# A change to a kernel

A Trainium2 kernel in Tile. Each change is traced through the code before it is run; then its result is given, and at the end why.

## The inputs

From the reference program:

~~~python
D_MODEL = 1024
BATCH = 1
SEQ = 256
DEPTH = 2
CTX_LEN = 256
GRID_W = 64
EPS = 1e-6
ROPE_BASE = 10000.0
Q_BLOCK = 128
MLA_HEADS = 8
MLA_Q_RANK = 384
MLA_KV_RANK = 256
MLA_NOPE = 64
MLA_ROPE = 32
MLA_V = 64
MLA_SCALE = (MLA_NOPE + MLA_ROPE) ** -0.5
GLA_HEADS = 4
GLA_DK = 64
GLA_DV = 128
GLA_GATE_RANK = 16
GLA_GATE_TAU = 16.0
GLA_CHUNK = 64
GLA_QK_W = GLA_HEADS * GLA_DK
GLA_V_W = GLA_HEADS * GLA_DV
NA_HEADS = 8
NA_HEAD_DIM = 64
NA_KH = 8
NA_KW = 16
NA_W = NA_HEADS * NA_HEAD_DIM
NA_SCALE = NA_HEAD_DIM ** -0.5
FFN_HIDDEN = ((8 * D_MODEL + 3 * 256 - 1) // (3 * 256)) * 256
N_BRANCH = 3
MLA_OUT_W = MLA_HEADS * MLA_V
A_SPLITS = (MLA_Q_RANK, MLA_KV_RANK, MLA_ROPE)
B_SPLITS = (GLA_QK_W, GLA_QK_W, GLA_V_W, GLA_V_W, GLA_GATE_RANK, GLA_GATE_RANK)
C_SPLITS = (NA_W, NA_W, NA_W)
GROUP_SPLITS = (sum(A_SPLITS), sum(B_SPLITS), sum(C_SPLITS), N_BRANCH * D_MODEL)
IN_WIDTH = sum(GROUP_SPLITS)
kernel_name = "hybrid_mla_gla_natten_adaln_trunk"
~~~

The reference program's inputs, by name, type and shape:

~~~text
x: float32 [1, 256, 1024]
c: float32 [1, 1024]
ctx: float32 [1, 256, 1024]
c_ctx: float32 [1024]
w_mod: float32 [2, 1024, 6144]
b_mod: float32 [2, 6144]
norm1_w: float32 [2, 1024]
w_in: float32 [2, 1024, 6848]
mla_q_norm_w: float32 [2, 384]
mla_kv_norm_w: float32 [2, 256]
mla_w_q_up: float32 [2, 384, 768]
mla_w_kv_up: float32 [2, 256, 1024]
gla_w_gate_f: float32 [2, 16, 256]
gla_b_gate_f: float32 [2, 256]
gla_w_gate_b: float32 [2, 16, 256]
gla_b_gate_b: float32 [2, 256]
gla_norm_w: float32 [2, 128]
na_rpb: float32 [2, 8, 15, 31]
w_a_o: float32 [2, 512, 1024]
w_b_o: float32 [2, 512, 1024]
w_c_o: float32 [2, 512, 1024]
w_out: float32 [2, 1024, 1024]
norm2_w: float32 [2, 1024]
w_ffn_in: float32 [2, 1024, 5632]
w_ffn_out: float32 [2, 2816, 1024]
final_norm_w: float32 [1024]
~~~

## The kernel

This version passes the check below. Parts that the changes do not touch are left out, as marked.

~~~python
from contextlib import ExitStack
import numpy as np
import concourse.bass as bass
import concourse.tile as tile
from concourse import mybir
from concourse._compat import with_exitstack
F32 = mybir.dt.float32
F32R = mybir.dt.float32r
I32 = mybir.dt.int32
U32 = mybir.dt.uint32
AF = mybir.ActivationFunctionType
ALU = mybir.AluOpType
AX = mybir.AxisListType
L = 2
D = 1024
KD = 8
NT = 512
EPS = 1e-6
MLA_SCALE = 96.0 ** -0.5
HID = 22
CAPS = {"s": 70, "raw": 3, "hi": 3, "lo": 3, "wm": 2, "sm": 24, "b": 8}
HORIZON = {"s": 30000.0, "b": 12000.0, "sm": 20000.0}
SWITCH = 3000.0
EARLY = 4
RAW = 3
FT0 = 6000.0
GROUPS = ((0, 8), (8, 15), (15, 22))
# ... lines 28 to 76 left out
def unit_size(u):
    kind, spec = u
    if kind == "misc":
        return 512
    if kind == "qup":
        return 768
    if kind in ("kup", "vup"):
        return 1024
    return sum(s[2] for s in spec)
class _View:
    def __init__(self, buf, p0, p1, cols, chain, dtype):
        self.buf, self.p0, self.p1, self.cols, self.chain, self.dtype = buf, p0, p1, cols, chain, dtype
    @property
    def shape(self):
        return [self.p1 - self.p0] + list(self.cols.shape)
    def __getitem__(self, idx):
        full = idx if isinstance(idx, tuple) else (idx,)
        p = full[0]
        a, b, _ = p.indices(self.p1 - self.p0)
        cols = self.cols[full[1:]] if len(full) > 1 else self.cols
        return _View(self.buf, self.p0 + a, self.p0 + b, np.asarray(cols), self.chain + (("i", idx),), self.dtype)
    def bitcast(self, dt):
        return _View(self.buf, self.p0, self.p1, self.cols, self.chain + (("b", dt),), dt)
    def rearrange(self, pattern, **kw):
        if pattern == "p a b -> p (a b)":
            cols = self.cols.reshape(-1)
        elif pattern == "p (c s) -> p c s":
            cols = self.cols.reshape(-1, kw["s"])
        else:
            raise ValueError(pattern)
        return _View(self.buf, self.p0, self.p1, cols, self.chain + (("r", pattern, kw),), self.dtype)
    def real(self):
        ap = self.buf.real
        for c in self.chain:
            if c[0] == "i":
                ap = ap[c[1]]
            elif c[0] == "b":
                ap = ap.bitcast(c[1])
            else:
                ap = ap.rearrange(c[1], **c[2])
        return ap
    def region(self):
        c = self.cols
        if self.buf.space == "psum":
            return (0, 128, 0, 1 << 30, None)
        lo, hi = int(c.min()), int(c.max()) + 1
        return (self.p0, self.p1, lo, hi, None if hi - lo == c.size else frozenset(c.reshape(-1).tolist()))
def _meets(a, b):
    if a[1] <= b[0] or b[1] <= a[0] or a[3] <= b[2] or b[3] <= a[2]:
        return False
    if a[4] is None and b[4] is None:
        return True
    sa = a[4] if a[4] is not None else range(a[2], a[3])
    sb = b[4] if b[4] is not None else range(b[2], b[3])
    if a[4] is None:
        return any(x in sa for x in sb)
    return any(x in sb for x in sa) if b[4] is None else not sa.isdisjoint(sb)
class _Buf:
    def __init__(self, tag, shape, dtype, name, space):
        self.tag, self.shape, self.dtype, self.name, self.space = tag, shape, dtype, name, space
        self.reads, self.writes, self.first, self.real, self.slot = [], [], None, None, None
        self.left = 0
        self.used = {}
# ... lines 140 to 142 left out
    def __init__(self, plan, eng):
        self.plan, self.eng = plan, eng
    def __getattr__(self, name):
        return lambda *a, **k: self.plan.record(self.eng, name, a, k)
TABLE = {AF.Exp: 0, AF.Tanh: 0, AF.Ln: 5, AF.Silu: 18}
SEM = {("pe", "pe"): 0.0, ("act", "act"): 130.0, ("dve", "dve"): 125.0, ("act", "dve"): 140.0, ("dve", "act"): 140.0,
       ("pe", "act"): 210.0, ("pe", "dve"): 210.0, ("act", "pe"): 230.0, ("dve", "pe"): 230.0}
class _Plan:
    def __init__(self, caps, horizon):
        self.ops, self.caps, self.horizon = [], caps, horizon
        self.tensor, self.vector, self.scalar, self.sync = (_Engine(self, e) for e in ("pe", "dve", "act", "sp"))
        self.bufs, self.pinned, self.last_pe, self.lead = [], False, None, set()
    def tile(self, tag, shape, dtype, name, space="sbuf"):
        b = _Buf(tag, shape, dtype, name, space)
        self.bufs.append(b)
        n = 1
        for s in shape[1:]:
            n *= s
        return _View(b, 0, shape[0], np.arange(n).reshape(shape[1:]), (), dtype)
    def record(self, eng, name, args, kw):
# ... lines 163 to 178 left out
        w = [v for v in w if isinstance(v, _View)]
        if name == "copy_predicated" or (name == "matmul" and not kw.get("start", True)):
            r.append(w[0])
        deps = set()
# ... lines 183 to 229 left out
    def price(eng, name, w, r, kw):
# ... lines 231 to 244 left out
        if eng == "act":
            c = (50 if psum else 95) + 0.833 * n
            for k in ("bias", "scale"):
                c += 93 if isinstance(kw.get(k), _View) else 0
            return c + (90 if "accum_out" in kw else 0), 0
# ... lines 250 to 256 left out
    def schedule(self):
        ops = self.ops
        n = len(ops)
        for o in ops:
            o.succ, o.ndeps, o.ready, o.end, o.seen = [], len(o.deps), 0.0, None, False
            o.banks = [b for b in o.bufs if b.space == "psum"] if o.eng != "pe" else []
        for o in ops:
# ... lines 264 to 323 left out
        def fits(o, t):
            for b in o.bufs:
                if b.slot is not None:
                    continue
                if b.tag in self.horizon and o.due + lag - t > self.horizon[b.tag]:
                    return False
                have = sum(1 for x in slots[b.tag] if x[2] is None and x[0] <= t)
                rank = 0
# ... lines 332 to 337 left out
                if have <= rank:
                    return False
            return True
        while done < n:
            e = min((x for x in free if cand[x]), key=lambda x: wake.get(x, free[x]))
# ... lines 343 to 426 left out
            if e == "pe":
                o.seen = True
                while pe_at < len(pe_order) and pe_order[pe_at].seen:
                    pe_at += 1
# ... lines 431 to 434 left out
    def emit(self, nc, tc, sb, ps):
        order = self.schedule()
        eng = {"pe": nc.tensor, "dve": nc.vector, "act": nc.scalar, "sp": nc.sync}
        def real(v):
            return v.real() if isinstance(v, _View) else v
        with tc.manual_schedule():
            for o in order:
                for b in o.allocs:
                    pool = ps if b.space == "psum" else sb
                    b.real = pool.tile(b.shape, b.dtype, tag=f"{b.tag}{b.slot[1]}", name=b.name, bufs=1)
                getattr(eng[o.eng], o.name)(*[real(a) for a in o.args], **{k: real(v) for k, v in o.kw.items()})
@with_exitstack
def tile_trunk(ctx: ExitStack, tc: tile.TileContext, xin, wst, wm0, wmt, cbc_in, ct_in, cols_in, fin_in,
               glan_in, gw_in, nab_in, const_in, out):
    nc = _Plan(CAPS, HORIZON)
    def const_tile(shape, dt, tag, name):
        return nc.tile(tag, shape, dt, name)
    def slab(name, dt=F32, shape=None):
        return nc.tile("s", shape or [128, 512], dt, name)
    def wtile(tag, name, dt=F32, shape=None):
        return nc.tile(tag, shape or [128, 1024], dt, name)
    def small(name):
        return nc.tile("sm", [128, 8], F32, name)
    def bank(name, shape=None):
        return nc.tile("b", shape or [128, 512], F32, name, "psum")
    if True:
        units = [layer_units(l) for l in range(L)]
        base = [0, len(units[0])]
        stream = []
        for l in range(L):
            for i, u in enumerate(units[l]):
                stream.append((base[l] + i, unit_size(u)))
                n_out0 = len(u[1]) if u[1] else 0
        def find(l, kind):
            return [i for i, u in enumerate(units[l]) if u[0] == kind]
        seq = []
        outs = find(0, "out")
        last_f2 = find(0, "f2")[-8:]
        for i, u in enumerate(units[0]):
            seq.append((i, unit_size(u)))
            if i == outs[-1]:
                seq += [(j, unit_size(units[0][j])) for j in outs]
            if i == last_f2[-1]:
                seq += [(j, unit_size(units[0][j])) for j in last_f2]
        for i, u in enumerate(units[1]):
            seq.append((base[1] + i, unit_size(u)))
        state = {"pos": 0}
        def take(n_units=1):
            r = []
            for i in range(state["pos"], state["pos"] + n_units):
                idx, n = seq[i]
                raw = wtile("raw", f"raw{i}")
                nc.sync.dma_start(raw[:, :n], wst[idx, :, :n])
                hi = wtile("hi", f"hi{i}", F32R)
                lo = wtile("lo", f"lo{i}", F32R)
                split_to(hi[:, :n], lo[:, :n], raw[:, :n])
                r.append((hi, lo))
            state["pos"] += n_units
            return r if n_units > 1 else r[0]
        const = const_tile([128, 2050], F32, "const", "const")
        ident = const[:, 0:128]
        ones = const[:, 128:256]
        tri = (const[:, 256:384], const[:, 384:512])
        cosT = const[:, 512:768]
        sinT = const[:, 768:1024]
        gmask = (const[:, 1024:1536].bitcast(U32), const[:, 1536:2048].bitcast(U32))
        ct = const_tile([128, 8, 2], F32, "ct", "ct")
        h = []
        for k in range(KD):
            t = slab(f"x{k}")
            nc.sync.dma_start(t, xin[k])
            h.append(t)
        cols = []
        for l in range(L):
            t = const_tile([128, 69], F32, f"cols{l}", f"cols{l}")
            cols.append(t)
        fin = const_tile([128, 8], F32, "fin", "fin")
        cbc = const_tile([128, 2, 1024], F32, "cbc", "cbc")
        zc = const_tile([128, 3], F32, "zc", "zc")
        nc.vector.memset(zc[:, 0:1], 0.0)
        nc.vector.memset(zc[:, 1:2], 1.0)
        zero, one = zc[:, 0:1], zc[:, 1:2]
        warm = slab("warm")
        nc.vector.memset(warm, 0.0)
        wps = bank("warm", [128, 512])
        for _ in range(3):
            nc.tensor.matmul(wps, warm[:, 0:128], warm, start=True, stop=True)
        nc.scalar.activation(zc[:, 2:3], zero, AF.Silu, bias=zero)
        md = [const_tile([128, 2, 48], F32, f"md{l}", f"md{l}") for l in range(L)]
        Acol = [const_tile([128, 2, 16], F32, f"ac{l}", f"ac{l}") for l in range(L)]
        gh = [const_tile([128, 2, 8], F32, f"gh{l}", f"gh{l}") for l in range(L)]
        def mod_finish(l, chunk, vs=(0, 1)):
            s = slice(8 * chunk, 8 * chunk + 8)
            for v in vs:
                nc.vector.tensor_tensor(out=md[l][:, v, s], in0=md[l][:, v, s], in1=cols[l][:, 21 + 8 * chunk : 29 + 8 * chunk], op=ALU.add)
                if chunk in (1, 4):
                    w = 0 if chunk == 1 else 1
                    nc.vector.scalar_tensor_tensor(out=Acol[l][:, v, 8 * w : 8 * w + 8], in0=md[l][:, v, s], scalar=1.0,
                                                   in1=cols[l][:, 8 * w : 8 * w + 8], op0=ALU.add, op1=ALU.mult)
                if chunk == 2:
                    nc.vector.tensor_scalar(out=gh[l][:, v], in0=md[l][:, v, s], scalar1=0.5, scalar2=None, op0=ALU.mult)
        junk = const_tile([128, 1024], mybir.dt.bfloat16, "junk", "junk")
        def mod_jobs(l, chunks, vs):
            jobs = []
            tiles = {}
            def load(m):
                t = wtile("wm", f"wm{l}_{m}")
                nc.sync.dma_start(t, wmt[l, m])
                tiles[m] = t
            ms = [8 * c + i for c in chunks for i in range(8)]
            def job(i):
                def run():
                    if i == 0:
                        load(ms[0])
                    if i + 1 < len(ms):
                        load(ms[i + 1])
                    m = ms[i]
                    t = tiles.pop(m)
                    for v in vs:
                        nc.vector.scalar_tensor_tensor(out=junk, in0=t, scalar=1.0, in1=cbc[:, v], op0=ALU.mult, op1=ALU.mult,
                                                             accum_out=md[l][:, v, m : m + 1])
                    if m % 8 == 7:
                        mod_finish(l, m // 8, vs)
                return run
            return [job(i) for i in range(len(ms))]
        def drive(mains, filler=None, ftotal=1.0, mods=(), head=0.0):
# ... lines 561 to 564 left out
            for _, g in mains:
                for c in g():
                    done += c
                    while filler is not None and fdone < ftotal * (done - head) / (total - head):
# ... lines 569 to 571 left out
                        else:
                            fdone += f
                    nc.pinned = True
                    while mi < nm and mi < nm * done / total:
                        mods[mi]()
                        mi += 1
                    nc.pinned = False
            if filler is not None:
                for _ in filler:
                    pass
            while mi < nm:
                mods[mi]()
                mi += 1
        def gemm(ps, lhs, rhs, ks, width):
            n = len(ks)
            c = 0
            for i, k in enumerate(ks):
                lh, ll = lhs(k)
                rh, rl = rhs(k)
                nc.tensor.matmul(ps, lh, rh, start=(i == 0), stop=False)
                nc.tensor.matmul(ps, lh, rl, start=False, stop=False)
                nc.tensor.matmul(ps, ll, rh, start=False, stop=(i == n - 1))
                c += 3 * max(107, width * 0.42)
                if i % 2 == 1 and i < n - 1:
                    yield c
                    c = 0
            yield c
        def split_to(hi, lo, src):
            nc.scalar.copy(hi, src)
            nc.vector.tensor_tensor(out=lo, in0=src, in1=hi.bitcast(F32), op=ALU.subtract)
        def rsqrt(src, scale, n, name):
            v = small(name + "v")[:, :n]
            a = small(name + "a")[:, :n]
            b = small(name + "b")[:, :n]
            y = small(name + "y")[:, :n]
            nc.vector.tensor_scalar(out=v, in0=src, scalar1=scale, scalar2=EPS, op0=ALU.mult, op1=ALU.add)
            nc.vector.tensor_scalar(out=y.bitcast(I32), in0=v.bitcast(I32), scalar1=-0.5, scalar2=float(0x5F3759DF), op0=ALU.mult, op1=ALU.add)
            for _ in range(3):
                nc.vector.tensor_tensor(out=a, in0=y, in1=y, op=ALU.mult)
                nc.vector.scalar_tensor_tensor(out=b, in0=a, scalar=-0.5, in1=v, op0=ALU.mult, op1=ALU.mult)
                nc.vector.scalar_tensor_tensor(out=y, in0=b, scalar=1.5, in1=y, op0=ALU.add, op1=ALU.mult)
            return y
        def rstd(accs, n, scale, name):
            ps = bank(name + "p", [128, 512])
            for j in range(n // 128):
                for i, a in enumerate(accs):
                    nc.tensor.matmul(ps[:, j : j + 1], a[:, 128 * j : 128 * j + 128], one, start=(i == 0), stop=(i == len(accs) - 1))
            return rsqrt(ps[:, : n // 128], scale, n // 128, name)
        def spread(y, n, name):
            dg = slab(name + "d")
            for j in range(n // 128):
                nc.vector.tensor_scalar(out=dg[:, 128 * j : 128 * j + 128], in0=ident, scalar1=y[:, j : j + 1], scalar2=None, op0=ALU.mult)
            bc = bank(name + "b", [128, 512])
            nc.tensor.matmul(bc[:, :n], ones, dg[:, :n], start=True, stop=True)
            return bc
        def rstd_bc(accs, n, scale, name, res):
            y = rstd(accs, n, scale, name)
            yield 900
            res.append(spread(y, n, name))
            yield 900
        def square_acc(accs, src, i, n, name, apart=True):
            t = slab(name)[:, : src.shape[-1]]
            nc.scalar.activation(t, src, AF.Square, bias=zero)
            if 0 < i < n - 1 or (i == n - 1 and not apart):
                nc.vector.tensor_tensor(out=accs[0], in0=accs[0], in1=t, op=ALU.add)
            else:
                accs.append(t)
        def norm_mod(l, which, v, c0, n, acc, hs, uh, ul, name, res=None):
            res = [] if res is None else res
            yield from rstd_bc(acc, n, 1.0 / D, name, res)
            bc = res[0]
            sh0 = 0 if which == 0 else 24
            for k in range(KD):
                t = slab(f"{name}t{k}")[:, :n]
                hi, lo, sh = uh[k][:, c0 : c0 + n], ul[k][:, c0 : c0 + n], md[l][:, v, sh0 + k : sh0 + k + 1]
                nc.vector.scalar_tensor_tensor(out=t, in0=hs[k][:, c0 : c0 + n], scalar=Acol[l][:, v, 8 * which + k : 8 * which + k + 1],
                                               in1=bc[:, :n], op0=ALU.mult, op1=ALU.mult)
                nc.scalar.activation(hi, t, AF.Identity, bias=sh)
                nc.vector.scalar_tensor_tensor(out=lo, in0=t, scalar=sh, in1=hi.bitcast(F32), op0=ALU.add, op1=ALU.subtract)
            yield 100
        def softmax_items(lat_only, S_fn, V, heads, bias_fn, fin_fn, name):
            items = [(hp, s, q, e) for hp in range(heads // 2) for s in range(1 if lat_only else 2) for q in range(2) for e in range(2)]
            P, PT = {}, {}
            def st_S(it):
                hp, s, q, e = it
                hh = 2 * hp + e
                nk = 512 if s == 0 else 256
                k0 = 0 if s == 0 else 256
                ps = bank(f"{name}s{hh}_{s}_{q}", [128, 512])
                S_fn(ps[:, :nk], hh, 256 * s + 128 * q, k0, nk)
                if s == 0 and bias_fn is not None:
                    bias_fn(ps, hh, q)
                m = small("m")
                nc.vector.tensor_reduce(out=m[:, 1:2], in_=ps[:, :nk], op=ALU.max, axis=AX.X, negate=True)
                p = slab(f"{name}p{hh}_{s}_{q}")
                nc.scalar.activation(p[:, :nk], ps[:, :nk], AF.Exp, bias=m[:, 1:2], accum_out=m[:, 2:3])
# ... lines 668 to 671 left out
            def st_T(it):
                hp, s, q, e = it
                n = 4 if s == 0 else 2
                p = P.pop(it)
                if q == 0:
                    PT[hp, s, e] = [slab(f"{name}pt{hp}_{s}_{e}_{a}", shape=[128, 2, 256]) for a in range(n // 2)]
                ps = bank(f"{name}t{hp}_{s}_{q}_{e}", [128, 4, 128])
                for k in range(n):
                    nc.tensor.transpose(ps[:, k], p[:, 128 * k : 128 * k + 128], ident)
                for a in range(n // 2):
                    nc.scalar.copy(PT[hp, s, e][a][:, :, 128 * q : 128 * q + 128], ps[:, 2 * a : 2 * a + 2])
                return 107 * n
# ... lines 684 to 710 left out
        NF = 5
        wrow, fr, fw, rraw = {}, {}, {}, {}
        homes = ["raw", "raw", "raw", "hi", "hi", "hi", "lo", "lo", "lo", "raw", "raw", "raw", "hi", "hi", "wm", "wm"]
        def load_rows(chunk, m):
            for half in range(2):
                t = wtile(homes.pop(0), f"wmr{chunk}{m}{half}", shape=[128, 4, 256])
                nc.sync.dma_start(t, wm0[chunk, m, half])
                wrow[chunk, m, half] = t
        def load_first(q):
            for p in range(3):
                t = slab(f"fr{p}{q}", shape=[128, 2, 256])
                for i in range(2 * p, min(2 * p + 2, NF)):
                    nc.sync.dma_start(t[:, i % 2], wst[i, :, 256 * q : 256 * q + 256])
                fr[p, q] = t
        def split_first(q):
            for p in range(3):
                n = min(2, NF - 2 * p)
                hi, lo = slab("fh", F32R, [128, 2, 256]), slab("fl", F32R, [128, 2, 256])
                split_to(hi[:, :n], lo[:, :n], fr[p, q][:, :n])
                fw[p, q] = (hi, lo)
        def row_sums(sets):
            ps = bank("mr")
            for i, (chunk, m) in enumerate(sets):
                for half in range(2):
                    w = wrow.pop((chunk, m, half))
                    for j in range(4):
                        nc.tensor.matmul(ps[32 * j : 32 * j + 32, 256 * i : 256 * i + 256], ctp[:, 4 * half + j], w[:, j], start=(half == 0), stop=(half == 1))
            row = slab("mrow")
            nc.scalar.copy(row[:, : 256 * len(sets)], ps[:, : 256 * len(sets)])
            return row
        def row_cols(sets, row):
            pt = bank("mt", [128, 4, 2])
            c = cols[0]
            for i in range(2 * len(sets)):
                nc.tensor.matmul(pt[:, i], row[:, 128 * i : 128 * i + 128], sel, start=True, stop=True)
            for i in range(2 * len(sets)):
                chunk, m = sets[i // 2]
                k = 2 * m + i % 2
                if chunk:
                    nc.vector.tensor_scalar(out=md[0][:, :, 8 + k], in0=pt[:, i], scalar1=c[:, 29 + k : 30 + k], scalar2=None, op0=ALU.add)
                    nc.vector.tensor_scalar(out=Acol[0][:, :, k], in0=md[0][:, :, 8 + k], scalar1=1.0, scalar2=c[:, k : k + 1], op0=ALU.add, op1=ALU.mult)
                else:
                    nc.vector.tensor_scalar(out=shp[:, k, 0:2], in0=pt[:, i], scalar1=c[:, 21 + k : 22 + k], scalar2=None, op0=ALU.add)
        def raw_u(k):
            a, b = slab(f"xh{k}", F32R), slab(f"xl{k}", F32R)
            for v in range(2):
                cv = slice(256 * v, 256 * v + 256)
                nc.scalar.activation(a[:, cv], h[k][:, cv], AF.Identity, bias=zero, scale=Acol[0][:, v, k : k + 1])
                nc.vector.scalar_tensor_tensor(out=b[:, cv], in0=h[k][:, cv], scalar=Acol[0][:, v, k : k + 1], in1=a[:, cv].bitcast(F32),
                                               op0=ALU.mult, op1=ALU.subtract)
            rraw[k] = (a, b)
        uh = [slab(f"uh0_{k}", F32R) for k in range(KD)]
        ul = [slab(f"ul0_{k}", F32R) for k in range(KD)]
        def final_u(k):
            for v in range(2):
                cv, s = slice(256 * v, 256 * v + 256), shp[:, k, v : v + 1]
                t = slab(f"n0t{k}")[:, :256]
                nc.vector.scalar_tensor_tensor(out=t, in0=h[k][:, cv], scalar=Acol[0][:, v, k : k + 1], in1=bcs[:, cv], op0=ALU.mult, op1=ALU.mult)
                nc.scalar.activation(uh[k][:, cv], t, AF.Identity, bias=s)
                nc.vector.scalar_tensor_tensor(out=ul[k][:, cv], in0=t, scalar=s, in1=uh[k][:, cv].bitcast(F32), op0=ALU.add, op1=ALU.subtract)
        nc.pinned = True
        nc.sync.dma_start(ct, ct_in)
        nc.sync.dma_start(const[:, 0:256], const_in[:, 0:256])
        nc.sync.dma_start(cols[0], cols_in[0])
        nc.pinned = False
        load_rows(1, 0)
        load_first(0)
        ctp = slab("ctp", shape=[128, 8, 32])
        nc.vector.memset(ctp, 0.0)
        shp = slab("shp", shape=[128, 8, 32])
        nc.vector.memset(shp, 0.0)
        nc.scalar.activation(ctp[:, :, 0:2], ct, AF.Silu, bias=zero)
        sel = small("sel")[:, 0:2]
        nc.vector.tensor_tensor(out=sel, in0=ident[:, 0:2], in1=ident[:, 32:34], op=ALU.add)
        for i in (64, 96):
            nc.vector.tensor_tensor(out=sel, in0=sel, in1=ident[:, i : i + 2], op=ALU.add)
        for m in range(1, 4):
            load_rows(1, m)
            load_first(m)
        for m in range(4):
            load_rows(0, m)
        def warm_up(n):
            for _ in range(n):
                nc.tensor.matmul(wps, warm[:, 0:128], warm, start=True, stop=True)
        row_cols([(1, 0)], row_sums([(1, 0)]))
        warm_up(2)
        zps = [bank(f"zf{i}") for i in range(NF)]
        plan = {0: [(1, 1)], 2: [(1, 2), (1, 3)], 4: [(0, 0), (0, 1)], 6: [(0, 2), (0, 3)]}
        accs = []
        for k in range(KD):
            square_acc(accs, h[k], k, KD, f"sq0_{k}")
        for k in range(KD):
            if k % 2 == 0:
                split_first(k // 2)
            raw_u(k)
            ws = [[x[:, i % 2, 128 * (k % 2) : 128 * (k % 2) + 128] for x in fw[i // 2, k // 2]] for i in range(NF)]
            for i in range(NF):
                nc.tensor.matmul(zps[i], ws[i][0], rraw[k][0], start=(k == 0), stop=False)
                nc.tensor.matmul(zps[i], ws[i][1], rraw[k][0], start=False, stop=False)
            if k in plan:
                row = row_sums(plan[k])
            if k == 3:
                y = rstd(accs, 512, 1.0 / D, "n0")
            if k == 7:
                pb = [bank("zb"), bank("zb")]
                for p in range(3):
                    n = min(2, NF - 2 * p)
                    o = pb[p // 2][:, 256 * (p % 2) : 256 * (p % 2) + 128 * n]
                    for r in range(2):
                        for j in range(4):
                            kk = 4 * r + j
# ... lines 822 to 826 left out
            for i in range(NF):
                nc.tensor.matmul(zps[i], ws[i][0], rraw[k][1], start=False, stop=(k == KD - 1))
            if k in plan:
                row_cols(plan[k], row)
            if k == 4:
                bc = spread(y, 512, "n0")
                bcs = slab("n0s")
                nc.scalar.copy(bcs, bc)
            if k == 6:
                for kk in range(4):
# ... lines 837 to 840 left out
        for i in range(NF):
            nc.tensor.matmul(pt[:, i], rows[i // 4][:, 128 * (i % 4) : 128 * (i % 4) + 128], sel, start=True, stop=True)
        zb = slab("zbc", shape=[128, NF, 2])
        nc.vector.tensor_copy(zb, pt)
        zts = []
        for i in range(NF):
            t = slab("zt0")
            nc.vector.tensor_tensor(out=t, in0=zps[i], in1=bcs, op=ALU.mult)
            for v in range(2):
                cv = slice(256 * v, 256 * v + 256)
                nc.vector.tensor_scalar(out=t[:, cv], in0=t[:, cv], scalar1=zb[:, i, v : v + 1], scalar2=None, op0=ALU.add)
            zts.append(t)
# ... lines 853 to 857 left out
        for i in range(4):
            nc.sync.dma_start(cbc[:, i // 2, 512 * (i % 2) : 512 * (i % 2) + 512], cbc_in[i : i + 1].partition_broadcast(128))
        nc.pinned = True
        nc.scalar.activation(cbc[:, 0], cbc[:, 0], AF.Silu, bias=zero)
        nc.scalar.activation(cbc[:, 1], cbc[:, 1], AF.Silu, bias=zero)
        nc.pinned = False
        nc.sync.dma_start(const[:, 256:2050], const_in[:, 256:2050])
        nc.sync.dma_start(fin, fin_in)
        h = None
        pre = None
        for l in range(L):
            last = l == L - 1
            NQ = 256 if last else 512
            nq = NQ // 128
            gw = const_tile([128, 512], F32R, "gw", f"gw{l}")
            gwr = slab("gwr")
            nc.sync.dma_start(gwr[0:98], gw_in[l])
            nc.scalar.copy(gw[0:98], gwr[0:98])
            nc.vector.tensor_scalar(out=gwr[64:98], in0=gwr[64:98], scalar1=const[64:98, 2048:2049], scalar2=None, op0=ALU.mult)
            nc.vector.scalar_tensor_tensor(out=gw[64:98], in0=gw[64:98].bitcast(F32), scalar=const[64:98, 2049:2050], in1=gwr[64:98],
                                           op0=ALU.mult, op1=ALU.add)
            gn = const_tile([128, 128], F32, "gn", f"gn{l}")
            nc.sync.dma_start(gn, glan_in[l])
            cl = cols[l]
            def fm(n, evac, nk=8, hi=uh, lo=ul, cols_n=128):
                def g():
                    w = take()
                    ps = bank("z")
                    yield from gemm(ps[:cols_n, :n], lambda k: (w[0][:, cols_n * k : cols_n * (k + 1)], w[1][:, cols_n * k : cols_n * (k + 1)]),
                                    lambda k: (hi[k][:, :n], lo[k][:, :n]), range(nk), n)
                    evac(ps)
                return (nk * 3 * max(107, n * 0.42), g)
            def tm(ntok, evac):
                def g():
                    w = take(2)
                    for t in range(ntok):
                        ps = bank("zt")
                        yield from gemm(ps[:, :256], lambda k: (uh[k][:, 128 * t : 128 * t + 128], ul[k][:, 128 * t : 128 * t + 128]),
                                        lambda k: (w[k // 4][0][:, 256 * (k % 4) : 256 * (k % 4) + 256], w[k // 4][1][:, 256 * (k % 4) : 256 * (k % 4) + 256]),
                                        range(8), 256)
                        evac(t, ps)
                return (ntok * 24 * 109, g)
            qf, kf = [], []
            accq, acck = [], []
            def ev_qd(i):
                def e(ps):
                    square_acc(accq, ps[:, :NQ], i, 3, f"sqq{i}", False)
                    t = slab(f"qf{i}")
                    nc.scalar.activation(t[:, :NQ], ps[:, :NQ], AF.Identity, bias=zero, scale=cl[:, 16 + i : 17 + i])
                    qf.append(t)
                return e
            def ev_kd(i):
                def e(ps):
                    square_acc(acck, ps, i, 2, f"sqk{i}", False)
                    t = slab(f"kf{i}")
                    nc.scalar.activation(t, ps, AF.Identity, bias=zero, scale=cl[:, 19 + i : 20 + i])
                    kf.append(t)
                return e
            lra = slab("lra", F32R)
            kr = slab("kr", F32R)
            def rope(x, r, n):
                sw = slab("ropesw")
                nc.vector.stream_shuffle(out=sw[r, :256], in_=x[r, :256], mask=[(i + 16) % 32 for i in range(32)])
                nc.vector.tensor_tensor(out=x[r, :256], in0=x[r, :256], in1=cosT[r], op=ALU.mult)
                nc.vector.tensor_tensor(out=sw[r, :256], in0=sw[r, :256], in1=sinT[r], op=ALU.mult)
                nc.vector.tensor_tensor(out=x[r, :256], in0=x[r, :256], in1=sw[r, :256], op=ALU.add)
            def ev_misc(ps):
                nc.scalar.copy(lra[0:32], ps[0:32])
                nc.vector.tensor_tensor(out=lra[32:64], in0=ps[0:32], in1=lra[0:32].bitcast(F32), op=ALU.subtract)
                nc.scalar.copy(lra[64:96], lra[0:32].bitcast(F32))
                nc.scalar.activation(lra[96:98], const[96:98, 1024:1536], AF.Identity, bias=one[96:98], scale=0.0)
                x = slab("krx")
                nc.vector.tensor_copy(x[0:32], ps[32:64])
                rope(x, slice(0, 32), 512)
                nc.scalar.copy(kr[0:32], x[0:32])
                nc.scalar.copy(kr[32:64], kr[0:32].bitcast(F32))
                nc.vector.tensor_tensor(out=kr[64:96], in0=x[0:32], in1=kr[0:32].bitcast(F32), op=ALU.subtract)
                nc.scalar.copy(kr[96:128], kr[64:96].bitcast(F32))
            nk2, nq2, nkl = [], [], []
            up, dn = slice(0, 64), slice(64, 128)
            def ev_nk(ps):
                for r, z in ((up, dn), (dn, up)):
                    t, lo = slab("nkh", F32R), slab("nkl", F32R)
                    nc.scalar.copy(t[r], ps[r])
                    nc.vector.tensor_tensor(out=lo[r], in0=ps[r], in1=t[r].bitcast(F32), op=ALU.subtract)
                    nc.scalar.copy(t[z], t[r].bitcast(F32))
                    nc.vector.tensor_copy(lo[z], lo[r].bitcast(F32))
                    nk2.append(t)
                    nkl.append(lo)
            def ev_nq(ps):
                for r, z in ((up, dn), (dn, up)):
                    t = slab("nq", F32R)
                    nc.scalar.activation(t[r, :NQ], ps[r, :NQ], AF.Copy, scale=0.125)
                    nc.vector.scalar_tensor_tensor(out=t[z, :NQ], in0=ps[r, :NQ], scalar=0.125, in1=t[r, :NQ].bitcast(F32),
                                                   op0=ALU.mult, op1=ALU.subtract)
                    nq2.append(t)
            gates = {}
            def ev_gate(key):
                def e(ps):
                    t = slab("gt")
                    nc.scalar.activation(t[:, :NQ], ps[:, :NQ], AF.Tanh, bias=zero, scale=0.5)
                    gates[key] = t
                return e
# ... lines 961 to 986 left out
            def per_head(d, hh, name):
                if last and hh % 2:
                    d[hh] = d[hh - 1][0], NQ
                else:
                    d[hh] = slab(name, F32R), 0
                t, o = d[hh]
                return lambda r: t[r, o : o + NQ]
            def qup():
# ... lines 995 to 998 left out
                for i, (kind, h0) in enumerate(tiles):
# ... lines 1000 to 1005 left out
                    if kind == "n":
                        for j, (r, z) in enumerate(((up, dn), (dn, up))):
                            t = per_head(q2, h0 + j, "q2")
                            nc.scalar.activation(t(r), ps[r, :NQ], AF.Copy, scale=MLA_SCALE)
                            nc.vector.scalar_tensor_tensor(out=t(z), in0=ps[r, :NQ], scalar=MLA_SCALE, in1=t(r).bitcast(F32),
                                                           op0=ALU.mult, op1=ALU.subtract)
                    else:
                        x, xh, xl = slab("qrx"), slab("qrh", F32R), slab("qrl", F32R)
                        nc.scalar.activation(x[:, :NQ], ps[:, :NQ], AF.Copy, scale=MLA_SCALE)
                        rope(x, slice(0, 128), NQ)
                        split_to(xh[:, :NQ], xl[:, :NQ], x[:, :NQ])
                        for j in range(4):
                            t = per_head(qr, h0 + j, "qr")
                            b = slice(32 * j, 32 * j + 32)
                            nc.vector.tensor_copy(t(slice(0, 32)), xh[b, :NQ].bitcast(F32))
                            nc.vector.tensor_copy(t(slice(32, 64)), xl[b, :NQ].bitcast(F32))
                            nc.scalar.copy(t(slice(64, 96)), xh[b, :NQ].bitcast(F32))
                            nc.scalar.copy(t(slice(96, 128)), xl[b, :NQ].bitcast(F32))
            def kup():
                w = take()
                for i in range(4):
                    ps = bank("ku")
                    yield from gemm(ps, lambda k: (w[0][:, 256 * i + 128 * k : 256 * i + 128 * k + 128], w[1][:, 256 * i + 128 * k : 256 * i + 128 * k + 128]),
                                    lambda k: kn[k], range(2), 512)
                    for j, (r, z) in enumerate(((up, dn), (dn, up))):
                        t, lo = k2[2 * i + j], kl[2 * i + j] = slab("k2", F32R), slab("kl", F32R)
                        nc.scalar.copy(t[r], ps[r])
                        nc.vector.tensor_tensor(out=lo[r], in0=ps[r], in1=t[r].bitcast(F32), op=ALU.subtract)
                        nc.scalar.copy(t[z], t[r].bitcast(F32))
                        nc.vector.tensor_copy(lo[z], lo[r].bitcast(F32))
            def vup():
                w = take()
                for t in range(4):
                    ps = bank("vu")
                    yield from gemm(ps, lambda k: (kn[k][0][:, 128 * t : 128 * t + 128], kn[k][1][:, 128 * t : 128 * t + 128]),
                                    lambda k: (w[0][:, 512 * k : 512 * k + 512], w[1][:, 512 * k : 512 * k + 512]), range(2), 512)
                    v = slab(f"vm{t}")
                    nc.scalar.copy(v, ps)
                    vm.append(v)
            drive([(11700, qup), (5200, kup), (5200, vup)])
            yA = ([None] * 4, [None] * 4)
            def mla_S(ps, hh, q0, k0, nkk):
                (t, o), (tr, _) = q2[hh], qr[hh]
                c, kc = slice(o + q0, o + q0 + 128), slice(k0, k0 + nkk)
                nc.tensor.matmul(ps, t[:, c], k2[hh][:, kc], start=True, stop=False)
                nc.tensor.matmul(ps, t[:, c], kl[hh][:, kc], start=False, stop=False)
                nc.tensor.matmul(ps, tr[:, c], kr[:, kc], start=False, stop=True)
            nv = [None] * 4
            gv = [None] * 4
            gs = [None] * 4
            qq, kk = [None] * 4, [None] * 4
            def ev_v(dst, g):
                def e(t, ps):
                    if dst[t] is None:
                        dst[t] = slab("tv")
                    nc.scalar.copy(dst[t][:, 256 * g : 256 * g + 256], ps[:, :256])
                return e
            def ev_g(g):
                def e(t, ps):
                    if gs[t] is None:
                        gs[t] = slab(f"gs{t}")
                    th = slab("gth")
                    d = gs[t][:, 256 * g : 256 * g + 256]
                    nc.scalar.activation(th[:, :256], ps[:, :256], AF.Tanh, bias=zero, scale=0.5)
                    nc.vector.scalar_tensor_tensor(out=d, in0=th[:, :256], scalar=1.0, in1=ps[:, :256], op0=ALU.add, op1=ALU.mult)
                    for j in range(2):
                        dj = gs[t][:, 256 * g + 128 * j : 256 * g + 128 * j + 128]
                        nc.vector.tensor_tensor(out=dj, in0=dj, in1=gn, op=ALU.mult)
                return e
            def ev_dup(dst, i, n, scale):
                def e(ps):
                    for j in range(2):
                        t = slab("gqk")
                        src = ps[64 * j : 64 * j + 64, :n]
                        if scale == 1.0:
                            nc.scalar.copy(t[0:64, :n], src)
                            nc.vector.tensor_copy(t[64:128, :n], src)
                        else:
                            nc.scalar.activation(t[0:64, :n], src, AF.Copy, scale=scale)
                            nc.vector.tensor_scalar(out=t[64:128, :n], in0=src, scalar1=scale, scalar2=None, op0=ALU.mult)
                        dst[2 * i + j] = t
                return e
            def gla_decays():
                las, sp = [], []
                for t in range(4):
                    ps = bank("gz", [128, 512])
                    nc.tensor.matmul(ps, lra[0:98, 128 * t : 128 * t + 128], gw[0:98], start=True, stop=True)
                    a = slab("gab")
                    la = slab("gla")
                    nc.scalar.activation(a, ps, AF.Abs, bias=zero)
                    nc.vector.tensor_scalar(out=la, in0=ps, scalar1=0.0, scalar2=None, op0=ALU.min)
                    nc.scalar.activation(a, a, AF.Exp, bias=zero, scale=-1.0)
                    las.append(la)
                    sp.append(a)
                    yield 860
                for la, a in zip(las, sp):
                    nc.scalar.activation(a, a, AF.Ln, bias=one)
                    nc.vector.tensor_tensor(out=la, in0=la, in1=a, op=ALU.subtract)
                yield las
            dec = const_tile([128, 4, 8], F32, "dec", f"dec{l}")
            def gla_prep(las):
                for hh in range(4):
                    if hh % 2 == 0:
                        pc = [bank("gc", [128, 512]) for _ in range(2)]
                        for j in range(2):
                            for t in range(4):
                                for d in range(2):
                                    nc.tensor.matmul(pc[j][64 * d : 64 * d + 64, 128 * t : 128 * t + 128],
                                                     las[t][:, 128 * (hh + j) + 64 * d : 128 * (hh + j) + 64 * d + 64], tri[d], start=True, stop=True)
                    ps = pc[hh % 2]
                    ec, ei = slab("gec"), slab("gei")
                    nc.scalar.activation(ec, ps, AF.Exp, bias=zero)
                    nc.scalar.activation(ei, ps, AF.Exp, bias=zero, scale=-1.0)
                    ecv = ec.rearrange("p (c s) -> p c s", s=64)
                    nc.vector.tensor_copy(dec[0:64, hh], ecv[0:64, :, 63])
# ... lines 1121 to 1124 left out
            def fin_A(i, ps, w):
                yA[0][i], yA[1][i] = slab("yah", F32R), slab("yal", F32R)
                split_to(yA[0][i][:, :w], yA[1][i][:, :w], ps)
            def fill1():
                yield from softmax_items(last, mla_S, vm, 8, None, fin_A, "ma")
# ... lines 1130 to 1167 left out
            def na_S(ps, hh, q0, k0, nkk):
                nc.tensor.matmul(ps, nq2[hh][:, q0 : q0 + 128], nk2[hh][:, k0 : k0 + nkk], start=True, stop=False)
                nc.tensor.matmul(ps, nq2[hh][:, q0 : q0 + 128], nkl[hh][:, k0 : k0 + nkk], start=False, stop=True)
            def na_load(hh):
                t = slab(f"nab{hh}", shape=[128, 2, 256])
                nc.sync.dma_start(t, nab_in[l, hh])
                nbias[hh] = t
            def na_bias(ps, hh, q):
                if hh == 0 and q == 0:
                    na_load(0)
                if q == 0 and hh + 1 < 8:
                    na_load(hh + 1)
                nc.vector.tensor_tensor(out=ps[:, :256], in0=ps[:, :256], in1=nbias[hh][:, q], op=ALU.add)
            def fin_C(i, ps, w):
                yCf[i] = slab("ycf")
                nc.scalar.copy(yCf[i][:, :w], ps)
            def fill2():
                yield from softmax_items(last, na_S, nv, 8, na_bias, fin_C, "na")
# ... lines 1186 to 1302 left out
            def split_C():
                for i in range(4):
                    yC[0][i], yC[1][i] = slab("ych", F32R), slab("ycl", F32R)
                    split_to(yC[0][i][:, :NQ], yC[1][i][:, :NQ], yCf[i][:, :NQ])
                    yCf[i] = None
                yield 1
# ... lines 1309 to 1320 left out
            def resid(n, ps, c0, w, col, acc, nm):
                nc.vector.scalar_tensor_tensor(out=h[n][:, c0 : c0 + w], in0=ps, scalar=col, in1=h[n][:, c0 : c0 + w], op0=ALU.mult, op1=ALU.add)
                if acc is not None:
                    square_acc(acc, h[n][:, c0 : c0 + w], n, KD, nm, last or c0 > 0)
            def wout(v, acc):
                c0 = 256 * v
                def mk(n):
                    def g():
                        w = take()
                        ps = bank("wo")
                        yield from gemm(ps[:, :256], lambda k: (w[0][:, 128 * k : 128 * k + 128], w[1][:, 128 * k : 128 * k + 128]),
                                        lambda k: (mh[k][:, c0 : c0 + 256], ml[k][:, c0 : c0 + 256]), range(8), 256)
                        resid(n, ps[:, :256], c0, 256, gh[l][:, v, n : n + 1], acc, "n2sq")
                        if last:
                            raw_mod(n)
                    return g
# ... lines 1337 to 1340 left out
            def raw_mod(k):
                a, sh = Acol[l][:, 0, 8 + k : 9 + k], md[l][:, 0, 24 + k : 26 + k]
                nc.scalar.activation(rh[k][:, 256:258], sh, AF.Identity, bias=zero)
                nc.vector.tensor_tensor(out=rl[k][:, 256:258], in0=sh, in1=rh[k][:, 256:258].bitcast(F32), op=ALU.subtract)
                nc.scalar.activation(rh[k][:, :256], h[k][:, :256], AF.Identity, bias=zero, scale=a)
                nc.vector.scalar_tensor_tensor(out=rl[k][:, :256], in0=h[k][:, :256], scalar=a, in1=rh[k][:, :256].bitcast(F32),
                                               op0=ALU.mult, op1=ALU.subtract)
# ... lines 1348 to 1357 left out
            def ffn_gemm(ws, ps, c0, w, raw):
                ah, al = (rh, rl) if raw else (uh, ul)
                return gemm(ps[:, c0 : c0 + w], lambda k: (ws[0][:, 128 * k : 128 * k + 128], ws[1][:, 128 * k : 128 * k + 128]),
                            lambda k: (ah[k][:, c0 : c0 + w], al[k][:, c0 : c0 + w]), range(8), w)
# ... lines 1362 to 1378 left out
            def ffn_in_tile(j):
                def g():
                    wg, wu = take(2)
                    pgt, pu = bank("fg"), bank("fu")
                    raw = last and j < RAW
                    for ww, ps in ((wg, pgt), (wu, pu)):
                        yield from ffn_gemm(ww, ps, 0, 258 if raw else NQ, raw)
                    ffn_hidden(j, pgt, pu, raw)
                return (48 * max(107, NQ * 0.42), g)
# ... lines 1388 to 1402 left out
            def ffn_in_first():
                def g():
                    ws = list(take(2)) + [take()]
                    ps = [bank(n) for n in ("fg", "fu", "fg")]
                    for c0 in (0, 256):
                        for i in range(3):
                            yield from ffn_gemm(ws[i], ps[i], c0, 256, False)
                    ffn_hidden(0, ps[0], ps[1], False)
                    wu, pu = take(), bank("fu")
                    yield from ffn_gemm(wu, pu, 0, 512, False)
                    ffn_hidden(1, ps[2], pu, False)
                return (96 * 215, g)
            def ffn_out_tile(gi, n, c0, w, acc):
                j0, j1 = GROUPS[gi]
                def g():
                    wt = take()
                    ps = bank("fo")
                    yield from gemm(ps[:, c0 : c0 + w], lambda j: (wt[0][:, 128 * (j - j0) : 128 * (j - j0) + 128], wt[1][:, 128 * (j - j0) : 128 * (j - j0) + 128]),
                                    lambda j: (hid[j][0][:, c0 : c0 + w], hid[j][1][:, c0 : c0 + w]), range(j0, j1), w)
                    for v in range(2):
                        a, b = max(c0, 256 * v), min(c0 + w, 256 * v + 256)
                        if b > a:
                            resid(n, ps[:, a:b], a, b - a, md[l][:, v, 40 + n : 41 + n], acc, "n1sq")
                return ((j1 - j0) * 3 * max(107, w * 0.42), g)
# ... lines 1427 to 1470 left out
    sb = ctx.enter_context(tc.tile_pool(name="sb", bufs=1))
    ps = ctx.enter_context(tc.tile_pool(name="ps", bufs=1, space=bass.MemoryType.PSUM))
    nc.emit(tc.nc, tc, sb, ps)
def _constants(np):
# ... lines 1475 to 1489 left out
    c[:, 1024:1536] = np.tile(le, (1, 4))
    c[:, 1536:2048] = np.tile(ge, (1, 4))
# ... lines 1492 to 1534 left out
    def colt(v):
        return v.reshape(-1, 128).T
# ... lines 1537 to 1557 left out
_INS = ["xin", "wst", "wm0", "wmt", "cbc", "ct", "cols", "fin", "glan", "gw", "nab", "const"]
def kernel(**inputs):
# ... lines 1560 to 1567 left out
    for name in _INS:
        a = arrays[name]
        feeds[f"in_{name}"] = a
        args.append(nc.dram_tensor(f"in_{name}", a.shape, _mybir.dt.from_np(a.dtype), kind="ExternalInput").ap())
    args.append(nc.dram_tensor("out", (256, 1024), _mybir.dt.float32, kind="ExternalOutput").ap())
# ... lines 1573 to 1578 left out
~~~

## The check

Each version is built for the chip and then run in the instruction-level simulator with its race detector on. The run must end, and the outputs must be finite and agree with the reference within bounds. A version can fail by a data race, a semaphore race, a deadlock, NaN or inf, wrong values, a read of memory that it has not written, or a refusal by the build. The simulator fills memory that was never written with NaN and refuses most reads of bytes that still belong to an earlier tile. Tile gives a tile its slot at its first write; tiles of one tag take their slots in the order in which the code first writes them, while other ready work may be reordered; a deadlock over slots is found when the kernel is built.

## Change 1, to the kernel above

~~~diff
--- before.py
+++ after.py
@@ -498,6 +498,8 @@
         cosT = const[:, 512:768]
         sinT = const[:, 768:1024]
         gmask = (const[:, 1024:1536].bitcast(U32), const[:, 1536:2048].bitcast(U32))
+        ones_r = const_tile([128, 128], F32R, "onesr", "onesr")
+        nc.vector.tensor_copy(ones_r, ones)
         ct = const_tile([128, 8, 2], F32, "ct", "ct")
         h = []
         for k in range(KD):
@@ -618,11 +620,18 @@
                     nc.tensor.matmul(ps[:, j : j + 1], a[:, 128 * j : 128 * j + 128], one, start=(i == 0), stop=(i == len(accs) - 1))
             return rsqrt(ps[:, : n // 128], scale, n // 128, name)
         def spread(y, n, name):
-            dg = slab(name + "d")
-            for j in range(n // 128):
-                nc.vector.tensor_scalar(out=dg[:, 128 * j : 128 * j + 128], in0=ident, scalar1=y[:, j : j + 1], scalar2=None, op0=ALU.mult)
+            m = n // 128
+            dh, dl = slab(name + "d", F32R), slab(name + "e", F32R)
+            yh, yl = small(name + "h").bitcast(F32R)[:, :m], small(name + "l")[:, :m]
+            nc.vector.tensor_copy(yh, y[:, :m])
+            nc.vector.tensor_tensor(out=yl, in0=y[:, :m], in1=yh.bitcast(F32), op=ALU.subtract)
+            for j in range(m):
+                c = slice(128 * j, 128 * j + 128)
+                nc.vector.tensor_scalar(out=dh[:, c], in0=ident, scalar1=yh.bitcast(F32)[:, j : j + 1], scalar2=None, op0=ALU.mult)
+                nc.scalar.activation(dl[:, c], ident, AF.Copy, scale=yl[:, j : j + 1])
             bc = bank(name + "b", [128, 512])
-            nc.tensor.matmul(bc[:, :n], ones, dg[:, :n], start=True, stop=True)
+            nc.tensor.matmul(bc[:, :n], ones_r, dh[:, :n], start=True, stop=False)
+            nc.tensor.matmul(bc[:, :n], ones_r, dl[:, :n], start=False, stop=True)
             return bc
         def rstd_bc(accs, n, scale, name, res):
             y = rstd(accs, n, scale, name)
~~~

### Trace

1. The diff, hunk by hunk.
 - Hunk 1, in the constants: a new buffer `ones_r = const_tile([128, 128], F32R, "onesr", "onesr")`, 512 bytes per partition under its own tag, and a VectorE copy `nc.vector.tensor_copy(ones_r, ones)`, where `ones` is `const[:, 128:256]`. Both stand before `ct`, the `x{k}` loads and `zc`.
 - Hunk 2, `spread`: the one fp32 slab `dg` becomes two F32R slabs `dh`, `dl` (tag "s"). Two smalls `yh`, `yl` (tag "sm") are added. Per 128 columns there is one VectorE write of `dh` and one ScalarE write of `dl`.
 - Same hunk: the single fp32 matmul into `bc` (tag "b", one bank) becomes two F32R matmuls, `start=True, stop=False` and then `start=False, stop=True`.

2. Hunk 1, space. Bytes per partition from the printed tiles:
 - "s" 70 x 2048 = 143360; "raw", "hi", "lo" 3 x 4096 each = 36864; "wm" 2 x 4096 = 8192; "sm" 24 x 32 = 768. Subtotal 189184.
 - const 8200, padded to 8224; ct 64; two cols of 276 padded to 288 = 576; fin 32; cbc 8192; zc 32; md 2 x 384 = 768; ac 2 x 128 = 256; gh 2 x 64 = 128; junk 2048; gw 2048; gn 512; dec 128. Subtotal 23008.
 - The total before is 212192. Adding 512 gives 212704. Under the Trainium skill's SBUF page, 224 KiB less 16 KiB of descriptor scratch is about 208 KiB, or about 212,800 bytes, so about 100 bytes remain.
 Long-lived tiles in omitted lines would count too, and those are not shown. The printed sum fits, narrowly, and no refusal can be derived from it.

3. Hunk 1, who writes `const[:, 128:256]` before the copy reads it? The code in recorded order is:
 - `const = const_tile([128, 2050], F32, "const", "const")` only makes a `_Buf`, with empty `reads` and `writes` and `real` None. It records no instruction.
 - `ident`, `ones`, `tri`, `cosT`, `sinT` and `gmask` are views and record nothing.
 - `nc.vector.tensor_copy(ones_r, ones)` is recorded here.
 - Then come the loads `nc.sync.dma_start(t, xin[k])` for k = 0 to 7, the memsets of `zc` and `warm`, three warm matmuls, and the Silu on `zc`.
 - Much later, after `def final_u`, stands `nc.sync.dma_start(const[:, 0:256], const_in[:, 0:256])`. Last, after the first projections, stands `nc.sync.dma_start(const[:, 256:2050], ...)`.
 The lines between the creation of `const` and the new copy are all printed, and none of them writes it. The code printed before `const` (`units`, `seq`, `take`) cannot write it either, because the name does not exist yet. At the copy, no write of columns 128 to 255 has been recorded.

4. Could the plan's scheduler put the DMA first anyway? `record` is partly left out. It gathers `deps` for each operation from what has been recorded, and `schedule` works with `len(o.deps)` for each one. A dependency points back to an earlier recorded operation. The copy reads `const` when that buffer has no writer, so it gets no edge from the DMA. The DMA is recorded later and writes bytes that the copy reads. A tracker of write-after-read puts the DMA behind the copy, not ahead of it. If the order were free instead, the copy would wait for nothing: it is ready at time 0, while the DMA needs about 2 us to complete. In neither case is the copy given the 1.0 values.

5. Could an earlier read of `const` in the passing version show such a read to be harmless? The consumers before the change are:
 - `sel` from `ident[:, 0:2]`, recorded after the DMA of columns 0 to 255.
 - `ident` and `ones` in `spread`, first called at k == 4 of the main loop, also after it.
 - `const[96:98, 1024:1536]` in `ev_misc` and `const[64:98, 2048:2049]` for `gw`, after the second DMA.
 The body of `spread` stands above the DMA in the text but runs below it. The new copy differs because it stands at the top level of `tile_trunk` and is recorded immediately. It is the only reader of `const` before a writer.

6. What happens at that read? `emit` runs `pool.tile(...)` for the buffers in `o.allocs`, and `real(v)` then slices `self.buf.real`. Whether `const` is in the copy's `allocs` depends on omitted lines. If it is, the tile is made and read without a write. If it is not, `real` is still None when it is indexed and the build stops. Taking the first access as the allocation, VectorE reads 128 columns that nothing has filled. The memory there is never-written NaN, and the tile's first write, which gives it its slot, comes only later with the DMA. Were the read let through, `ones_r` would hold NaN, and every `spread` result with it.

7. Hunk 2, the split. `yh` is `y` rounded to F32R and `yl = y - yh`. `dh` is ident times `yh` and `dl` is ident times `yl`. The writes cover c = 0:128 up to 384:512 when m = 4, and 0:256 when m = 2. Both matmuls read `[:, :n]`, with n = 512 or 256, so every byte read was written. `dl` is written as F32R by ScalarE, which rounds the small part only; the sum recovers `y` closely. This part of the arithmetic holds.

8. Hunk 2, legality. The inputs are SBUF with partition start 0. `yh.bitcast(F32)[:, j : j + 1]` and `yl[:, j : j + 1]` are [128, 1] fp32 scalars, which both engines take. The output `bc[:, :n]` is at most 512 fp32, one 2 KiB bank. `start=True` clears the bank's bits and the second matmul adds, in program order on TensorE. The stationary and moving operands are both F32R. No objection arises.

9. Hunk 2, slots. "sm" has 24 slots, and a norm uses v, a, b, y plus the two new ones, six in all. "s" takes one more short-lived slab against 70. At k == 4 the live slabs are many (8 x, 16 uh/ul, `fr`, `fw`, `xh`/`xl`, `zps` inputs), and `fits` is partly left out, so a stall cannot be counted from the printed lines. The writers of `dh` and `dl` wait on `y` and `ident`, and the two matmuls that free them wait on these, on `ones_r` and on a free bank for `bc`. No cycle is visible. The suspicion stays open but weak.

10. Weighing. The certain fault is the read of `const[:, 128:256]` by the new copy, recorded before the only DMA that fills those columns. It is met at the head of the kernel on every schedule. Space with about 100 bytes spare and slab pressure are only possible faults. If the builder itself stops on a tile with no address, the report would be a refusal; if the simulator lets the bytes through, it would be NaN. The forecast is a read of memory that was never written.

Verdict before the run: it reads memory that it has not written, or goes out of bounds (chance of passing: 4 in 100).

### Result

The version read memory that it had not written, or went out of bounds.

~~~text
RuntimeError: Attempt to read data for sbuf tensor const_63 (id: 6) accessed memory that's uninitialized
~~~

## Trying a fix

Step 3 found this: `const_63` is the `const` tile, and `tensor_copy(ones_r, ones)` reads its columns 128 to 255 before any write is recorded. The repair must record the copy after the DMA of `const[:, 0:256]` and before `spread`; beside the `sel` reads does both.

~~~diff
--- before.py
+++ after.py
@@ -500,5 +500,4 @@
         gmask = (const[:, 1024:1536].bitcast(U32), const[:, 1536:2048].bitcast(U32))
         ones_r = const_tile([128, 128], F32R, "onesr", "onesr")
-        nc.vector.tensor_copy(ones_r, ones)
         ct = const_tile([128, 8, 2], F32, "ct", "ct")
         h = []
@@ -794,4 +793,5 @@
         for i in (64, 96):
             nc.vector.tensor_tensor(out=sel, in0=sel, in1=ident[:, i : i + 2], op=ALU.add)
+        nc.vector.tensor_copy(ones_r, ones)
         for m in range(1, 4):
             load_rows(1, m)
~~~

The copy now depends on the DMA that fills columns 0 to 255, and every call of `spread` is recorded later. No buffer is added, and the failing version reached a simulated read, so its space and slots had passed the build. The remaining risks are a changed schedule, the ScalarE `AF.Copy` with a per-partition scale, and the rounding of the split. The split keeps nearly all of `y`, so passing is likely. Chance of passing: 88 in 100.

The patched version passed the check.

The run confirms that recording the copy beside the `sel` reads cures the fault; the patched version was not run on a chip. The only order added is the needed wait for the load of columns 0 to 255. Nothing of the change is given up: `ones_r`, the split and both F32R matmuls in `spread` stay. The printed code shows no other place to mend. The run tested both hunks together, so neither is proven alone.

## Why change 1 failed

The rule that decides the case is the check's own: a VectorE copy may not read bytes that nothing has written. A dependency can only come from an operation already in the record, so a load recorded later cannot serve an earlier reader. Before the change the call order protected `ones`: in the printed code it was read only inside `spread`. A chip would be harmed too (not run): `ones_r` would take leftover SBUF bytes in place of 1.0.

The trace in hindsight. The forecast of the trace was right. Step 3 decided it, with step 4 excluding a rescue by the scheduler.

Step 9 is false at "(8 x, 16 uh/ul": when `spread` runs at `k == 4`, no `uh`/`ul` slab is written, since the printed `final_u` writes them from `bcs`, which is filled only after that `spread`. Step 5's list of consumers is incomplete: the printed code also reads `ident` in the transposes of `st_T`, `cosT` and `sinT` in `rope`, and `tri` in `gla_prep`; all of these are recorded after both loads, so its conclusion stands.

Step 6 left open whether the build stops on a tile without an address; the message comes from a read of an sbuf tensor, so the build went through. The space sum of step 2 recounts to 212704, about 100 bytes spare; that this version built, and that the patched version with the same tiles passed, settles space and the slab pressure of step 9. Steps 4, 6 and 9 rested partly on left-out lines.

To carry over. When a change adds an instruction that reads a view of a loaded constant tile, find the DMA that fills those columns and check that it is recorded first; the line that creates the tile or view loads nothing.
